# A change to a kernel

A Trainium2 kernel in Tile. Each change is traced through the code before it is run; then its result is given, and at the end why.

## The inputs

From the reference program:

~~~python
D_MODEL = 1024
BATCH = 1
SEQ = 256
DEPTH = 4
N_MIXERS = 3
N_RET_LAYERS = (DEPTH + 2) // 3
N_CONV_LAYERS = (DEPTH + 1) // 3
N_ATTN_LAYERS = DEPTH // 3
RET_QK_DIM = 256
RET_HEADS = D_MODEL // RET_QK_DIM
RET_V_DIM = 2 * RET_QK_DIM
RET_CHUNK = 128
RET_ROPE_BASE = 10000.0
RET_QK_WIDTH = RET_HEADS * RET_QK_DIM
RET_V_WIDTH = RET_HEADS * RET_V_DIM
RET_IN_WIDTH = 2 * RET_QK_WIDTH + 2 * RET_V_WIDTH
CONV_WIDTH = 31
CONV_PAD = (CONV_WIDTH - 1) // 2
ATTN_HEAD_DIM = 64
ATTN_HEADS = D_MODEL // ATTN_HEAD_DIM
DILATION_GROUPS = ((128, 1), (512, 4), (2048, 16))
N_ATTN_GROUPS = len(DILATION_GROUPS)
ATTN_IN_WIDTH = N_ATTN_GROUPS * 3 * ATTN_HEADS * ATTN_HEAD_DIM
ROPE_THETA = 500000.0
ROT_DIM = ATTN_HEAD_DIM // 4
FFN_HIDDEN = -(-8 * D_MODEL // (3 * 256)) * 256
RMS_EPS = 1e-6
LN_EPS = 1e-5
MASK_VALUE = -1e30
DEPTH_2 = 2
N_META = 16
EPS = 1e-6
A_HEADS = 4
A_WIDTH = D_MODEL
A_HEAD_DIM = A_WIDTH // A_HEADS
A_CHUNK = 64
B_WIDTH = D_MODEL
B_BLOCKS = 8
def setup_inputs(seed=0):
    out = dict(first_inputs(seed))
    for name, value in second_inputs(seed + 1).items():
        if name != "x":
            out[name + "_2"] = value
    return out
def setup_inputs(seed=0):
    import zlib
    import numpy as np
    out = dict(_drawn_inputs(seed))
    spreads = {}
    factors = {'mlstm_norm_2': 4.501,
     'lru_conv_b_2': 8.0,
     'lru_b_r_2': 200.0,
     'lru_b_i_2': 64.0,
     'c_lambda_2': 8.0,
     'c_subln_2': 20.739,
     'norm_mlp_2': 2.836,
     'lru_w_r_2': 3.277}
    for name, (base, spread) in spreads.items():
        noise = np.random.default_rng([zlib.crc32(name.encode()), seed]).standard_normal(out[name].shape)
        drawn = base * np.exp(spread * noise) if base else spread * noise
        out[name] = __import__('jax').numpy.asarray(drawn.astype(out[name].dtype))
    for name, factor in factors.items():
        out[name] = (out[name] * factor).astype(out[name].dtype)
    return out
~~~

## The kernel

This version passes the check below. Parts that the changes do not touch are left out, as marked.

~~~python
import math
from collections import deque
from contextlib import ExitStack, contextmanager
import numpy as np
import concourse.bacc as bacc
import concourse.bass as bass
import concourse.tile as tile
from concourse import mybir
from concourse.bass_utils import run_bass_kernel_spmd
F32 = mybir.dt.float32
F32R = mybir.dt.float32r
BF16 = mybir.dt.bfloat16
AF = mybir.ActivationFunctionType
ALU = mybir.AluOpType
PSUM = bass.MemoryType.PSUM
# ... lines 16 to 49 left out
    f = np.float32
    c = {}
    c["ident"] = np.eye(128, dtype=f)
    c["ones"] = np.ones((128, 128), f)
    s = np.arange(128)
    c["tri"] = (s[:, None] <= s[None, :]).astype(f)
    inv = (1.0 / (f(10000.0) ** np.linspace(0.0, 1.0, 128, dtype=f))).astype(f)
    ang = inv[:, None] * np.arange(S, dtype=f)[None, :]
    c["rcs"] = np.stack([np.cos(ang), np.sin(ang)], 1).astype(f)
    m = np.arange(128)[:, None, None] + 128 * np.arange(2)[None, :, None]
    n = np.arange(S)[None, None, :]
    c["dp"] = np.stack([np.maximum(n - m, 0), np.maximum(m - n, 0)], 1).astype(f)
    inv = (f(500000.0) ** (-np.arange(0, 16, 2, dtype=f) / 16)).astype(f)
    perm = np.array([16 * a + 4 * i + j for j in range(4) for i in range(4) for a in range(16)])
    c["acs"] = _rope_rows(inv, perm.astype(f))
    c["ccs"] = _rope_rows(inv, np.arange(T2, dtype=f))
    mk = np.zeros((128, 2, 512), f)
    for qt in range(2):
        tq = perm[128 * qt:128 * qt + 128]
        mk[:, qt, 0:256] = np.where(np.abs(tq[:, None] - perm[None, :]) <= 64, 0.0, BIG)
        for g, dil in ((1, 4), (2, 16)):
            mk[:, qt, 128 + 128 * g:256 + 128 * g] = np.where(
                tq[:, None] % dil == tq[None, :] % dil, 0.0, BIG)
    c["amask"] = mk
    c["m32"] = (s[:, None] // 4 == np.arange(32)[None, :]).astype(f)
    c["cmask"] = np.where(s[None, :] <= s[:, None], 0.0, BIG).astype(f)
    return {k: np.ascontiguousarray(v.reshape(128, -1)) for k, v in c.items()}
def _rope_rows(inv, pos):
    f = np.float32
    ang = inv[:, None] * pos[None, :]
    cs, sn = np.cos(ang).astype(f), np.sin(ang).astype(f)
    out = np.zeros((128, 2, pos.size), f)
    out[:, 0] = 1.0
    for b in (0, 64):
        out[b:b + 8, 0] = cs
        out[b + 8:b + 16, 0] = cs
        out[b:b + 8, 1] = -sn
        out[b + 8:b + 16, 1] = sn
    return out
CSH = {k: v.shape[1] for k, v in shape_consts().items()}
SHUF = [(i + 8) % 16 if i < 16 else i for i in range(32)]
NBLK_TOTAL = 5768
LRU_B = 4
UW, RW = S + 31, S + 28
W2 = 320
class Bank:
    def __init__(self, t, name):
        self.t, self.name = t, name
    def __getitem__(self, k):
        return self.t[k]
class Times:
    def __init__(self):
        self.written = {}
    @staticmethod
    def span(ap):
        steps = [list(d) for d in ap.ap]
        o = ap.offset % steps[0][0] if steps[0][0] else ap.offset
        return o, o + sum((n - 1) * st for st, n in steps[1:] if st > 0) + 1
    def write(self, ap, t):
        a, b = self.span(ap)
        w = self.written.setdefault(ap.tensor.name, [])
        w[:] = [x for x in w if not (a <= x[0] and x[1] <= b)]
        w.append((a, b, t))
    def read(self, ap):
        w = self.written.get(ap.tensor.name)
        if not w:
            return 0.0
        a, b = self.span(ap)
        return max((x[2] for x in w if x[0] < b and a < x[1]), default=0.0)
class Engine:
    TABLE = {AF.Exp: 1, AF.Silu: 2, AF.Sigmoid: 3, AF.Sqrt: 4, AF.Gelu_apprx_tanh: 5, AF.Ln: 6}
    def __init__(self, kern, engine, kind):
        self.kern, self.engine, self.kind = kern, engine, kind
        self.clock = 0.0
        self.table = 0
    def cost(self, name, out, ins, args, more):
        n = out.free_size()
        if name in ("activation", "tensor_reduce", "tensor_tensor_reduce"):
            n = max([n] + [i.free_size() for i in ins])
        psum = any(i.space == PSUM for i in ins)
# ... lines 130 to 145 stand in the diff
            k = self.kern
            ap = [x for x in list(args) + list(kw.values()) if isinstance(x, bass.AP)]
            outs = [kw[x] for x in ("out", "accum_out") if x in kw]
            if "out" not in kw:
                outs.append(args[0])
            ins = [x for x in ap if not any(x is o for o in outs)]
            t = max([self.clock, k.lead * k.now] + [k.times.read(x) + 0.12 for x in ins])
            t += self.cost(name, outs[0] if "out" in kw else args[0], ins, list(args) + list(kw.values()), "accum_out" in kw)
            self.clock = t
            for o in outs:
                k.times.write(o, t)
            for x in ins:
                if x.space == PSUM:
                    tag = x.tensor.name.split("_")[0]
                    k.bank_free[tag] = max(k.bank_free.get(tag, 0.0), t)
            return f(*args, **kw)
        return call
class Kern:
    def __init__(self, nc, tc, ctx, ap, stop_after=None):
        self.nc, self.tc, self.ap = nc, tc, ap
        self.stop_after = stop_after
        P = lambda name, bufs, **kw: ctx.enter_context(tc.tile_pool(name=name, bufs=bufs, **kw))
        self.cp = P("const", 1)
        self.rawp = P("raw", 3)
        self.hip = P("hi", 7)
        self.lop = P("lo", 7)
        self.bk = P("bk", 1)
        self.sm = P("sm", 6)
        self.psp = P("ps", 1, space=PSUM)
        self.free = deque(f"b{i}" for i in range(8))
        self.keys = []
        self.nblk = 0
        self.q_hi, self.q_lo, self.raw = {}, {}, {}
        self.n_dma = 0
        self.n_split = 0
        self.nq = ap["w"].shape[0] * 2
        self.bg = []
        self.locks = {}
        self.now = 0.0
        self.times = Times()
        self.bank_free = {}
        self.ve, self.sc, self.gp = (Engine(self, e, n) for e, n in
                                     ((nc.vector, "v"), (nc.scalar, "s"), (nc.gpsimd, "g")))
        self.idle = False
        self.keep = 2
        self.feeder = None
        self.hold = -1
        self.lg = None
        self.lead = 1
    @contextmanager
    def phase(self, nhid):
        with ExitStack() as e:
            P = lambda name, bufs: e.enter_context(self.tc.tile_pool(name=name, bufs=bufs))
            self.hidp, self.wk, self.w1 = P("hid", max(nhid, 1)), P("wk", 2), P("w1", 1)
            self.keep = 2
            yield
    PD, PS = 5, 4
    def _load(self, n):
        t = self.rawp.tile([128, 2048], F32, name="raw", tag="raw")
        for a in range(n):
            c = slice(2048 // n * a, 2048 // n * (a + 1))
            self.nc.sync.dma_start(out=t[:, c], in_=self.ap["w"][self.n_dma][:, c])
        self.raw[self.n_dma] = t.rearrange("p (a b) -> p a b", a=2)
        self.n_dma += 1
    def _advance(self, q):
        while self.n_dma < self.nq // 2 and self.n_dma * 2 <= q + self.PD:
            self._load(1)
        while self.n_split < self.nq and self.n_split <= q + min(self.PS, q + 1):
            i = self.n_split
            src = self.raw[i // 2][:, i % 2]
            hi = self.hip.tile([128, 1024], F32R, name="hi", tag="hi")
            lo = self.lop.tile([128, 1024], F32R, name="lo", tag="lo")
            n = 2 if i == 0 else 1
            for a in range(n):
                c = slice(1024 // n * a, 1024 // n * (a + 1))
                self.sc.copy(hi[:, c], src[:, c])
                self.ve.tensor_tensor(lo[:, c], src[:, c], hi[:, c].bitcast(F32), ALU.subtract)
            self.q_hi[i], self.q_lo[i] = hi, lo
            if i % 2:
                self.raw.pop(i // 2)
            self.n_split += 1
    def blk(self, name, layer, r0, c0, n=1):
        q, pos = divmod(self.nblk, 8)
        assert pos + n <= 8
        if pos == 0:
            if self.nblk != self.hold:
                self._advance(q)
            self.q_hi.pop(q - 2, None)
            self.q_lo.pop(q - 2, None)
        for j in range(n):
            self.keys.append((name, layer, r0, c0 + 128 * j))
        self.nblk += n
        a, b = pos * 128, (pos + n) * 128
        return self.q_hi[q][:, a:b], self.q_lo[q][:, a:b]
    def pe(self, out, ins, cost):
# ... lines 241 to 247 stand in the diff
        n = rhs.shape[-1]
        if cost is not None:
            pass
# ... lines 251 to 257 stand in the diff
        self.nc.tensor.matmul(out, lhsT, rhs, start=start, stop=stop, skip_group_check=True)
    def tr(self, out, in_, ident):
        self.pe(out, (in_,), 0.11)
        self.nc.tensor.transpose(out, in_, ident)
    def w(self, *aps):
        return max([self.times.read(x.t if isinstance(x, Bank) else x) for x in aps]) + 0.05 - self.now
    def mmB(self, out, w, xk, start, stop):
        hi, lo = w
        xh, xl = xk
        self.mm(out, hi, xh, start, False)
        self.mm(out, hi, xl, False, False)
        self.mm(out, lo, xh, False, stop)
        self.pump()
    def mmA(self, out, w, xk, start, stop):
        hi, lo = w
        xh, xl = xk
        self.mm(out, xh, hi, start, False)
        self.mm(out, xh, lo, False, False)
        self.mm(out, xl, hi, False, stop)
        self.pump()
    def warm(self, n):
        w = self.q_hi[(self.nblk - 1) // 8]
        b = self.bank()
        for _ in range(n):
            self.nc.tensor.matmul(b[:, :S], w[:, :128], w[:, :S], start=True, stop=True, skip_group_check=True)
        self.rel(b)
    def bank(self):
        while not self.free:
            self.force()
        n = self.free.popleft()
        return Bank(self.psp.tile([128, 512], F32, name=n, tag=n), n)
    def rel(self, *banks):
        for b in banks:
            self.free.append(b.name)
    def need(self, n, keep=None):
        while len(self.free) < n + (0 if self.idle else self.keep if keep is None else keep):
            yield 0.3
        yield max(self.bank_free.get(b, 0.0) for b in list(self.free)[:n]) - self.now
        while len(self.free) < n:
            yield 0.3
        return [self.bank() for _ in range(n)]
    def lock(self, name, most=1):
        while self.locks.get(name, 0) >= most:
            yield 0.2
        self.locks[name] = self.locks.get(name, 0) + 1
    def unlock(self, name):
        self.locks[name] -= 1
    def spawn(self, gen, after=0.0):
        item = [gen, self.now + after]
        self.bg.append(item)
        return item
    def _step(self, item):
        try:
            wait = next(item[0]) or 0.0
            item[1] = self.now + wait
        except StopIteration:
            self.bg.remove(item)
    def pump(self):
        for item in list(self.bg):
            if item in self.bg and item[1] <= self.now:
                self._step(item)
    def force(self):
        assert self.bg
        self.idle = True
        item = min(self.bg, key=lambda i: i[1])
        self.now = max(self.now, item[1])
        self._step(item)
        self.idle = False
    def until(self, cond):
        n = 0
        while not cond():
            self.force()
            n += 1
            assert n < 10000
    def drain(self):
        self.until(lambda: not self.bg)
    def const(self, name, pool=None):
        t = (pool or self.w1).tile([128, CSH[name]], F32, name="c_" + name, tag="c_" + name)
        self.nc.scalar.dma_start(out=t, in_=self.ap["c_" + name])
        return t
# ... lines 338 to 437 left out
    def rms_stat(self, srcs, tiles, ps, w=None):
# ... lines 439 to 461 left out
    def bcast(self, rs, tiles, ps, o=0):
# ... lines 463 to 499 left out
        ps, = yield from self.need(1, 0)
# ... lines 501 to 683 left out
        ps = self.bank()
# ... lines 685 to 719 left out
    def retention(self, i, j):
# ... lines 721 to 788 left out
        def core(h):
            yield from self.lock("core")
# ... lines 791 to 801 left out
            at = self.w1.tile([128, 2, S], F32, name="at", tag="t1")
# ... lines 803 to 857 left out
            self.unlock("core")
# ... lines 859 to 878 left out
        self.post_begin(f"n{i}1", 4)
        for c in range(KD):
            for k in range(12, 16):
                self.out_mm(c, self.blk("ret_w_out", j, k * 128, c * 128), yk[k], False, k == 15)
            self.post_chunk(c)
    def ffn(self, i):
        nc = self.nc
        self.lead = 1
        hid = {}
        def evac(u, b):
            yield from self.wait_R()
            yield from self.lock("evac", 3)
            t = self.wk.tile([128, 2, S], F32, name="t1", tag="t1", bufs=3)
            pv = b[:, :2 * S].rearrange("p (a t) -> p a t", a=2)
            self.ve.tensor_tensor(t, pv, self.R[:, None, :S].to_broadcast([128, 2, S]), ALU.mult)
            self.rel(b)
            yield self.w(t)
            sg = self.wk.tile([128, S], F32, name="sg", tag="sg", bufs=3)
            self.sc.activation(sg, t[:, 0], AF.Silu)
            yield self.w(sg)
            h = self.wk.tile([128, S], F32, name="hf", tag="hf", bufs=3)
            self.ve.tensor_tensor(h, sg, t[:, 1], ALU.mult)
            hid[u] = self.splitp(h, S)
            self.unlock("evac")
        def w_in(k, u, g):
            return "ffn_w_in", i, k * 128, g * FF + u * 128
        B = [self.bank() for _ in range(4)]
        self.start_norm(S, TOK1)
        self.kouter(S, [(B[u], g * S, g == 0) for u in range(4) for g in range(2)],
                    lambda k, m: w_in(k, m // 2, m % 2))
        for u in range(4):
            self.spawn(evac(u, B[u]))
        if i == 0:
            self.spawn(self.ab_setup())
        def unit(u):
            p = self.bank()
            for g in range(2):
                for k in range(KD):
                    self.mmB(p[:, g * S:(g + 1) * S], self.blk(*w_in(k, u, g)), self.xk(k, S, u % 8 == 0), k == 0, k == KD - 1)
            self.spawn(evac(u, p))
        def out(u, c, last=False):
            self.out_mm(c, self.blk("ffn_w_out", i, u * 128, c * 128), hid[u], u == 0, last)
        nout = 0
        unit(4)
        self.out_alloc()
        for u in range(5, NU):
            unit(u)
            for _ in range(2 if u - nout > 3 else 1):
                self.until(lambda: nout in hid)
                for c in range(KD):
                    out(nout, c)
                nout += 1
        while nout < NU - 3:
            self.until(lambda: nout in hid)
            for c in range(KD):
                out(nout, c)
            nout += 1
        self.until(lambda: NU - 1 in hid)
        self.post_begin(f"n{i}3", NU - nout)
        for c in range(KD):
            for u in range(nout, NU):
                out(u, c, u == NU - 1)
            self.post_chunk(c)
    COPY, TAP = 4.0, 3.5
    def conv(self, i, j):
        nc = self.nc
        self.lead = 0
        cv = self.w1.tile([128, KD, S], F32, name="cv", tag="cv")
        K = self.w1.tile([128, S], F32, name="shift", tag="shift")
        self.bg_out = self.cp.tile([128, 8], F32, name="bg_out")
        self.ones256 = self.cp.tile([128, 1], F32, name="ones256")
        self.ve.tensor_tensor(self.bg_out, self.vec("cb_out", 0, 8), self.vec(f"n{i}1", 0, 8), ALU.mult)
        self.ve.memset(self.ones256, 1.0 / 256)
        m32 = self.const("m32")
        cwt = self.w1.tile([128, 256], F32, name="cwt")
        nc.scalar.dma_start(out=cwt, in_=self.ap["cwt"])
        ln, U = {}, {}
        done = set()
        def w_in(k, c, g):
            return "conv_w_in", j, k * 128, g * D + c * 128
        def evac(c, b):
            yield from self.wait_R()
            yield from self.lock("evac", 2)
            t = self.wk.tile([128, 2, S], F32, name="t1", tag="t1")
            u = self.wk.tile([128, UW], F32, name="U", tag="U", bufs=3)
            self.gp.memset(u[:, 0:15], 0.0)
            self.gp.memset(u[:, S + 15:], 0.0)
            yield self.w(b)
            pv = b[:, :2 * S].rearrange("p (a t) -> p a t", a=2)
            self.ve.tensor_tensor(t, pv, self.R[:, None, :S].to_broadcast([128, 2, S]), ALU.mult)
            self.rel(b)
            sg = self.wk.tile([128, S], F32, name="sg", tag="sg")
            yield self.w(t)
            self.sc.activation(sg, t[:, 1], AF.Sigmoid, bias=self.vec("cb_in", 8 + c))
            yield self.w(sg)
            self.ve.scalar_tensor_tensor(out=u[:, 15:15 + S], in0=t[:, 0], scalar=self.vec("cb_in", c), in1=sg,
                                         op0=ALU.add, op1=ALU.mult)
            self.unlock("evac")
            r = self.wk.tile([128, 4, RW], F32, name="cr", tag="cr", bufs=3)
            yield self.w(u) - 0.3
            x = u[:]
            ps = x.ap[0][0]
            for g in range(4):
                nc.scalar.dma_start(out=r[:, g], in_=bass.AP(x.tensor, x.offset + 32 * g * ps, [[ps, 32], [1, 4], [1, RW]]))
            self.times.write(r, max(self.now, self.times.read(u)) + self.COPY)
            U[c] = r
        COPY, TAP = self.COPY, self.TAP
        def tapw(c):
            w = self.wk.tile([128, 32, 32], F32, name="ctw", tag="ctw", bufs=3)
            self.gp.tensor_tensor(w, m32[:, None, :].to_broadcast([128, 32, 32]),
                                  cwt[:, 32 * c:32 * c + 32].unsqueeze(2).to_broadcast([128, 32, 32]), ALU.mult)
            return w
        def taps():
            ws = {c: tapw(c) for c in range(2)}
            for c in range(KD):
                while c not in U or c in (KD - 3, KD - 2) and "in" not in done:
                    yield 0.3
                yield self.w(U[c], ws[c])
                b, = yield from self.need(1)
                w = ws.pop(c)
                for q in range(8):
                    for g in range(4):
                        self.mm(b[32 * g:32 * g + 32, :S], w[:, 4 * q + g], U[c][:, g, 4 * q:4 * q + S], q == 0, q == 7,
                                TAP / 32)
                if c + 2 < KD:
                    ws[c + 2] = tapw(c + 2)
                self.spawn(combine(c, b))
                yield 0.0
        def combine(c, b):
            yield self.w(b)
            if "shift" in done:
                done.add(("shifted", c))
                self.ve.scalar_tensor_tensor(out=cv[:, c], in0=b[:, :S], scalar=self.vec("cb_dw", c), in1=K,
                                             op0=ALU.add, op1=ALU.subtract)
            else:
                self.sc.activation(cv[:, c], b[:, :S], AF.Identity, bias=self.vec("cb_dw", c))
            self.rel(b)
            done.add(("all", c))
        def stats():
            while not {("all", 0), ("all", 1)} <= done:
                yield 0.3
            yield self.w(cv[:, 0:2])
            b, = yield from self.need(1)
            self.rms_stat([cv[:, 0], cv[:, 1]], TOK1, b, self.ones256)
            mu = self.small([128, 3], "ms")
            yield self.w(b)
            self.ve.tensor_copy(mu[:, :2], b[:, :2])
            yield self.w(mu)
            self.bcast(mu, TOK1, b)
            yield self.w(b)
            self.sc.copy(K, b[:, :S])
            self.rel(b)
            yield self.w(K)
            done.add("shift")
            a1 = self.w1.tile([128, S], F32, name="a1", tag="a1")
            a2 = self.w1.tile([128, S], F32, name="a2", tag="a2")
            for c in range(KD):
                while ("all", c) not in done:
                    yield 0.2
                if ("shifted", c) not in done:
                    self.ve.tensor_tensor(cv[:, c], cv[:, c], K, ALU.subtract)
                yield self.w(cv[:, c])
                sq = self.wk.tile([128, S], F32, name="csq", tag="csq")
                if c == 0:
                    self.sc.activation(a2, cv[:, c], AF.Square)
                    continue
                self.sc.activation(sq, cv[:, c], AF.Square)
                if c < KD - 1:
                    self.gp.tensor_tensor(a1, cv[:, 0] if c == 1 else a1, cv[:, c], ALU.add)
                    yield self.w(sq)
                    self.gp.tensor_tensor(a2, a2, sq, ALU.add)
                if c == KD - 2:
                    yield self.w(a2)
                    b, = yield from self.need(1, 0)
                    self.sums(b, [a1, a2], True, False)
            self.sums(b, [cv[:, KD - 1]], False, True)
            warm = self.small([128, 1], "warm")
            self.sc.activation(warm, self.ones256, AF.Silu)
            yield self.w(sq)
            self.sums(b, [None, sq], False, True)
            self.warm(12)
            m = self.small([128, 4], "lnm")
            yield self.w(b)
            self.ve.tensor_copy(m, b[:, :4])
            q = self.small([128, 2], "lnq")
            self.ve.tensor_tensor(q, m[:, 0:2], m[:, 0:2], ALU.mult)
            self.ve.scalar_tensor_tensor(out=q, in0=m[:, 2:4], scalar=LN_EPS, in1=q, op0=ALU.add, op1=ALU.subtract)
            rs = self.small([128, 2], "lnr")
            self.gp.tensor_tensor(rs, q, self.half[:, :2], ALU.pow)
            nm = self.small([128, 2], "lnn")
            self.ve.scalar_tensor_tensor(out=nm, in0=m[:, 0:2], scalar=-1.0, in1=rs, op0=ALU.mult, op1=ALU.mult)
            yield self.w(rs)
            self.bcast(rs, TOK1, b)
            yield self.w(nm)
            self.bcast(nm, TOK1, b, S)
            self.warm(18)
            yield self.w(b)
            for k in range(KD):
                yield from self.lock("act", 2)
                self.spawn(act(k, b))
                yield 0.5
        yk = []
        def act(c, b):
            t = self.wk.tile([128, S], F32, name="hf", tag="hf")
            self.ve.tensor_tensor(t, cv[:, c], b[:, :S], ALU.mult)
            self.ve.tensor_tensor(t, t, b[:, S:2 * S], ALU.add)
            yield self.w(t)
# ... lines 1086 to 1094 left out
            self.unlock("act")
# ... lines 1096 to 1124 left out
    def attention(self, i, j):
# ... lines 1126 to 1185 left out
        def unit(c, q):
# ... lines 1187 to 1189 left out
            yield from self.lock("as", 3)
# ... lines 1191 to 1233 left out
            self.unlock("as")
# ... lines 1235 to 1309 left out
    def ab(self):
# ... lines 1311 to 1409 left out
        def core(h):
            while "em" not in G or (1, h, 1) not in st:
                yield 0.3
            yield from self.lock("core")
# ... lines 1414 to 1488 left out
            for c in range(2):
# ... lines 1490 to 1492 left out
                yield from self.lock("hid", 10)
# ... lines 1494 to 1502 left out
            self.unlock("core")
# ... lines 1504 to 1509 left out
        def rec(c, p):
            yield from self.lock("rec", 2)
# ... lines 1512 to 1518 left out
            for k in range(1, 4):
                yield self.ve.clock - self.now - 0.3
# ... lines 1521 to 1541 left out
            self.unlock("rec")
# ... lines 1543 to 1547 left out
        def rec_fin(cs):
# ... lines 1549 to 1559 left out
            for c in cs:
# ... lines 1561 to 1564 left out
                yield self.ve.clock - self.now - 0.3
# ... lines 1566 to 1569 left out
                yield self.ve.clock - self.now - 0.3
                yield from self.lock("hid", 10)
# ... lines 1572 to 1591 left out
        def partial(least):
            ready = [k for k in yk if k not in used]
            ready = ready[:5] if len(ready) >= least else []
            if 0 < len(ready) <= 13 - len(used):
                self.out2("ab_w_out_2", ready, yk, 0, None)
                used.update(ready)
                for _ in ready:
                    self.unlock("hid")
# ... lines 1600 to 1632 left out
    def mlp(self, l, gain, T):
        nc = self.nc
        hid = {}
        def evac(u, p):
            yield from self.wait_R()
            yield from self.lock("evac", 2)
# ... lines 1639 to 1647 left out
            self.unlock("evac")
# ... lines 1649 to 1665 left out
        self.out2("mlp_w2_2", list(range(16, 32)), hid, 14, gain, l, T)
    MO = 2
    NQ, NPV, NSO = 6,3,3
    def diff(self):
        nc = self.nc
        st, yk = {}, {}
        free = set(), set()
        def w_in(k, n):
            return "c_w_in_2", 0, k * 128, n[0] * 1024 + n[1] * 128
        ccs = self.const("ccs").rearrange("p (a t) -> p a t", a=2)
        cmask = self.const("cmask")
        names = [(w, h) for h in range(2) for w in range(3)]
        B = {n: self.bank() for n in names}
        self.start_norm(T2, TOKD)
        cut = lambda w: 0 if w else NM
        self.kouter(T2, [(B[n], 0, True) for n in names], lambda k, m: w_in(k, names[m]), lambda m: cut(names[m][0]))
        self.until(lambda: self.Rok)
        rs = self.rs
        qt = self.w1.tile([128, 2, S], F32, name="cqt", tag="cqt")
        kt = self.w1.tile([128, 2, T2], F32, name="ckt", tag="ckt")
        self.ve.tensor_tensor(kt, ccs, self.R[:, None, :].to_broadcast([128, 2, T2]), ALU.mult)
        self.ve.tensor_scalar(qt, kt[:, :, NM:], -0.125, None, ALU.mult)
        idb = self.w1.tile([128, 128], BF16, name="idb")
        mkb = self.w1.tile([128, 128], BF16, name="mkb")
        self.ve.tensor_copy(idb, self.ident)
        self.ve.tensor_copy(mkb, cmask)
        def keep(n, p):
            w, h = n
            T = T2 - cut(w)
            t = self.wk.tile([128, T], F32, name="cq", tag=f"p{w}", bufs=self.NQ)
            if w == 2:
                self.sc.copy(t, p[:, :T])
                self.rel(p)
            else:
                tab = (qt, kt)[w]
                sh = self.wk.tile([128, T2], F32, name="rsh2", tag="xb")[:, :T]
                t1 = self.wk.tile([128, T2], F32, name="rt12", tag="xc")[:, :T]
                self.ve.stream_shuffle(sh, p[:, :T], SHUF)
                self.ve.tensor_tensor(t1, p[:, :T], tab[:, 0], ALU.mult)
                self.rel(p)
                self.ve.tensor_tensor(sh, sh, tab[:, 1], ALU.mult)
                self.gp.tensor_tensor(t, t1, sh, ALU.add)
            st[n] = t
        def project(n):
            p = self.bank()
            o = cut(n[0])
            for k in range(KD):
                self.mmB(p[:, :T2 - o], self.blk(*w_in(k, n)), self.xtok(k, o, T2 - o, T2), k == 0, k == KD - 1)
            keep(n, p)
        NK, KO = (NM + 128, NM + 256), (0, NM + 128)
        KEYS = ((2, 0), (2, 0, 1))
        PLACE = {(0, 0): 0, (0, 1): 128, (1, 1): 256, (2, 0): 384, (2, 1): 512}
        def core(h):
            yield from self.lock("soft", self.NSO)
            q, k = st.pop((0, h)), st.pop((1, h))
            E = {}
            yield self.w(q, k)
            sp = yield from self.need(2)
            at = {}
            for tt in range(2):
                for a in range(2):
                    r = slice(64 * a, 64 * a + 64)
                    s = at[tt, a] = sp[a][:, KO[tt]:KO[tt] + NK[tt]]
                    self.mm(s, q[r, 128 * tt:128 * tt + 128], k[r, :NK[tt]], tt == 0, False)
            for tt in range(2):
                for a in range(2):
                    self.mm(at[tt, a][:, NK[tt] - 128:], idb, mkb, False, True)
            free[0].add(h)
            for tt in range(2):
                mn = self.small([128, 2], "cmn")
                den = self.small([128, 2], "cden")
                yield self.w(at[tt, 0], at[tt, 1])
                for a in range(2):
                    self.ve.tensor_reduce(out=mn[:, a:a + 1], in_=at[tt, a], op=ALU.min, axis=mybir.AxisListType.X)
                yield self.w(mn)
                for a in range(2):
                    s = self.wk.tile([128, T2], F32, name="cs", tag=f"cs{a}", bufs=2 * self.NSO)[:, :NK[tt]]
                    self.sc.activation(s, at[tt, a], AF.Exp, scale=-1.0, bias=mn[:, a:a + 1],
                                       accum_out=den[:, a:a + 1])
                    E[tt, a] = s
                E[tt] = den
            self.rel(*sp)
            pd = []
            for tt in range(2):
                rd = self.small([128, 2], "crd")
                o = self.wk.tile([128, T2], F32, name="pd", tag=f"pd{tt}")[:, :NK[tt]]
                yield self.w(E[tt], E[tt, 0], E[tt, 1])
                self.ve.reciprocal(rd, E[tt])
                self.ve.tensor_scalar(E[tt, 0], E[tt, 0], rd[:, 0:1], None, ALU.mult)
                self.ve.tensor_tensor(rd[:, 1:2], rd[:, 1:2], self.nlam, ALU.mult)
                self.ve.scalar_tensor_tensor(out=o, in0=E[tt, 1], scalar=rd[:, 1:2], in1=E[tt, 0],
                                             op0=ALU.mult, op1=ALU.add)
                pd.append(o)
                yield self.ve.clock - self.now - 0.3
            self.unlock("soft")
            yield from self.lock("pv", self.NPV)
            while (2, h) not in st:
                yield 0.3
            v = st.pop((2, h))
            yield self.w(v)
            pv, = yield from self.need(1)
            for tt, (t0, n) in enumerate(TOKD):
                self.tr(pv[:n, tt * 128:tt * 128 + 128], v[:, t0:t0 + n], self.ident)
            free[1].add(h)
            vt = self.wk.tile([128, 3, 128], F32, name="cvt", tag="cvt")
            pT = self.wk.tile([128, 640], F32, name="cpT", tag="as")
            self.gp.memset(vt[:, 2], 0.0)
            self.gp.memset(pT[:, 384:], 0.0)
            yield self.w(pv)
            for tt, (t0, n) in enumerate(TOKD):
                self.sc.activation(vt[:n, tt], pv[:n, tt * 128:tt * 128 + 128], AF.Copy, scale=rs[:n, tt:tt + 1])
            self.rel(pv)
            yield self.w(*pd)
            tp, op = yield from self.need(2)
            for (a, tt), o in PLACE.items():
                t0, n = TOKD[a]
                b, o = (tp, o) if o < 384 else (op, o - 128)
                self.tr(b[:n, o:o + 128], pd[tt][:, t0:t0 + n], self.ident)
            yield self.w(tp, op)
            self.sc.copy(pT[:, :384], tp[:, :384])
            self.sc.copy(pT[:NM, 384:], op[:NM, 256:512])
            self.rel(tp)
            ss = self.small([128, 2], "mss")
            yield self.w(pT, vt)
            for tt in range(2):
                for a in KEYS[tt]:
                    o = PLACE[a, tt]
                    self.mm(op[:, tt * 128:tt * 128 + 128], pT[:, o:o + 128], vt[:, a], a == 2, a == KEYS[tt][-1])
            yield self.w(op)
            for tt in range(2):
                junk = self.w1.tile([128, 128], F32, name="junk", tag="junk")
                self.sc.activation(junk, op[:, tt * 128:tt * 128 + 128], AF.Square, accum_out=ss[:, tt:tt + 1])
            rr = self.small([128, 2], "rr3")
            yield self.w(ss)
            self.ve.tensor_scalar(ss, ss, 1.0 / 128, EPS, ALU.mult, ALU.add)
            self.gp.tensor_tensor(rr, ss, self.half[:, :2], ALU.pow)
            yield self.w(rr)
            y = self.wk.tile([128, 2, 128], F32, name="cy", tag="cy")
            for tt in range(2):
                self.sc.activation(y[:, tt], op[:, tt * 128:tt * 128 + 128], AF.Copy, scale=rr[:, tt:tt + 1])
            self.rel(op)
            yield self.w(y)
            tp, = yield from self.need(1)
            for tt in range(2):
                self.tr(tp[:, tt * 128:tt * 128 + 128], y[:, tt], self.ident)
            hh = self.hidp.tile([128, S], F32R, name="hh", tag="hh")
            hl = self.hidp.tile([128, S], F32R, name="hl", tag="hl")
            yield self.w(tp)
            self.sc.activation(hh, tp[:, :S], AF.Copy, scale=self.sub2)
            yield self.w(hh)
            self.ve.scalar_tensor_tensor(out=hl, in0=tp[:, :S], scalar=self.sub2, in1=hh.bitcast(F32),
                                         op0=ALU.mult, op1=ALU.subtract)
            self.rel(tp)
            yk[h] = (hh, hl)
            self.unlock("pv")
        for n in names:
            keep(n, B[n])
        self.spawn(core(0))
        self.spawn(core(1))
        order = []
        for h in range(2, 8 + self.MO):
            if h < 8:
                order += [(0, h), (1, h)]
            if h - self.MO >= 2:
                order.append((2, h - self.MO))
        for w, h in order:
            self.until(lambda: h < self.NQ or h - self.NQ in free[w // 2])
            project((w, h))
            if w == 1:
                self.spawn(core(h))
        self.out2("c_w_out_2", list(range(8)), yk, 6, "mlp1", T=S)
    def final(self):
        nc = self.nc
        acc, sq, xf = self.f_acc, self.f_sq, self.f_x
        ps = self.bank()
        self.rms_stat([acc[:, :S], sq[:, :S]], TOK1, ps)
        self.warm(8)
        _, rs = self.rms_root(TOK1, EPS, ps)
        self.bcast(rs, TOK1, ps)
        for c in range(0, KD, 2):
            o = xf[c // 2]
            self.ve.tensor_tensor(o, o, ps[:, None, :S].to_broadcast([128, 2, S]), ALU.mult)
            (nc.sync, nc.scalar)[c // 2 % 2].dma_start(out=self.ap["out"][:, c:c + 2], in_=o)
    def dump(self):
        self.nc.sync.dma_start(out=self.ap["out"], in_=self.X[:, :, NM:])
    def build(self):
        self.setup()
        stop = self.stop_after
        with self.tc.tile_pool(name="bk1", bufs=1) as self.bk1:
            for i in range(4):
                self.layer1(i)
                if stop == i:
                    return self.dump()
        with self.phase(10):
            self.ab()
            self.drain()
        if stop == 4:
            return self.dump()
        with self.phase(20):
            self.mlp(0, "mix1", T2)
            self.drain()
# ... lines 1867 to 1941 left out
~~~

## The check

Each version is built for the chip and then run in the instruction-level simulator with its race detector on. The run must end, and the outputs must be finite and agree with the reference within bounds. A version can fail by a data race, a semaphore race, a deadlock, NaN or inf, wrong values, a read of memory that it has not written, or a refusal by the build. The simulator fills memory that was never written with NaN and refuses most reads of bytes that still belong to an earlier tile. Tile gives a tile its slot at its first write; tiles of one tag take their slots in the order in which the code first writes them, while other ready work may be reordered; a deadlock over slots is found when the kernel is built.

## Change 1, to the kernel above

~~~diff
--- before.py
+++ after.py
@@ -130,16 +130,16 @@
         ptr = sum(i.free_size() == 1 for i in ins)
         if self.kind == "v":
             fast = name in ("tensor_copy", "tensor_scalar") and not psum
-            return 0.068 + n / (1920 if fast else 960) + 0.06 * ptr
+            return 0.15 + n / (1920 if fast else 960) + 0.06 * ptr
         if self.kind == "s":
-            t = (0.05 if psum else 0.1) + n / 1200 + 0.09 * (ptr + more)
+            t = (0.16 if psum else 0.2) + n / 1200 + 0.09 * (ptr + more)
             func = next((x for x in args if isinstance(x, AF)), None)
             tab = self.TABLE.get(func)
             if tab is not None and tab != self.table:
                 self.table = tab
                 t += 1.3
             return t
-        return 0.6 if n < 8 else 0.15 + n / 475
+        return 0.72 if n < 8 else 0.2 + n / 475
     def __getattr__(self, name):
         f = getattr(self.engine, name)
         def call(*args, **kw):
@@ -241,7 +241,7 @@
         t = max([self.now] + [self.times.read(x) + 0.1 for x in ins] +
                 [self.bank_free.get(out.tensor.name.split("_")[0], 0.0) + 0.1])
         self.now = t + cost
-        self.times.write(out, self.now + 0.06)
+        self.times.write(out, self.now + 0.17)
     def mm(self, out, lhsT, rhs, start, stop, cost=None):
         if isinstance(out, Bank):
             out = out.t
@@ -251,7 +251,7 @@
         elif rhs.dtype == F32:
             cost = 4 * max(n, 64) / 2400 if n > 8 else 0.2
         elif rhs.dtype == F32R:
-            cost = max(n, 256) / 2400
+            cost = 0.229 if n > 272 else 0.1235 if n > 256 else 0.1135
         else:
             cost = max(n, 64) / 2400
         self.pe(out, (lhsT, rhs), cost)
~~~

### Trace

1. The diff, in order.
- Hunk 1, `Engine.cost`: the fixed terms rise, vector 0.068 to 0.15, scalar 0.05/0.1 to 0.16/0.2, gpsimd 0.6 to 0.72 and 0.15 to 0.2. It touches `Engine.clock`, `times.write` and `bank_free`.
- Hunk 2, `pe`: an output counts as written at `now + 0.17`, not `now + 0.06`.
- Hunk 3, `mm`: the F32R cost becomes a three-step value and moves `self.now`.
- No instruction, operand, shape, tag, `bufs` or semaphore is edited.

2. Do these numbers reach the chip? `call` ends in `return f(*args, **kw)` and `mm` in `nc.tensor.matmul(out, lhsT, rhs, ...)`; neither passes a cost. The numbers feed `self.w`, `need`, `pump` and `force`, so they alter the order in which generators emit instructions and which bank `free.popleft()` returns. Tile derives its waits from that order, so the hazards are emission order, slot lifetimes and the Python scheduler.

3. Hunk 3 by hand. n = 128 and n = 256: 0.1067 becomes 0.1135. n = 272: 0.1133 becomes 0.1235. n = 320: 0.1333 becomes 0.229. n = 512: 0.2133 becomes 0.229. Every branch is positive, so `now` still advances, and an `mmB` at n = 256 moves it at least 0.34 against 0.32. Producers finish later by 0.05 to 0.12 per instruction.

4. Can a consumer be emitted before its producer? In `ffn`, `out` follows `self.until(lambda: nout in hid)`. The tail has `until(NU - 1 in hid)` and then reads `hid[NU-3]` and `hid[NU-2]`. Three `evac` may hold the lock. Each waits on `self.w(t)` then `self.w(sg)`; engine clocks are monotone in emission order and `pump` walks `bg` in spawn order. An evac that takes the lock earlier emits `t` earlier, hence `sg` and `h` earlier. Overtaking needs two evacs polling the lock together, with the later one due first; a miss would be a KeyError at build. This is possible only in a narrow timing, since each `unit` has 3 matmuls for each of 16 `mmB` calls, about 5.4 time units, between spawns.

5. The `conv` branch that depends on time. `combine` tests `"shift" in done` and adds `("shifted", c)` in the same step as its write; otherwise `stats` subtracts `K` under `if ("shifted", c) not in done`, after `("all", c)`. For c = 0, 1 the shift cannot exist yet, so `stats` subtracts; for c = 2..7 exactly one of the two subtracts. `sc.copy(K, ...)` is emitted before `done.add("shift")`, so `K` is written before either read.

6. Slots in `conv`. Tag `ctw`, 3 slots: `tapw(0)`, `tapw(1)`, then `tapw(c + 2)` after the matmuls that read `w` of c; at most c+1 and c+2 are unread. Tag `cr`, 3 slots: `U[c+3]` reuses the slot of `U[c]`, read by the `taps` matmuls. Chunks 5 and 6 wait for `"in"`; chunks 5, 6, 7 fit the three slots if chunk 4 has been emitted, and an earlier DMA merely waits for its slot. Whether that wait closes a cycle depends on where the evacs are spawned, in lines 1096 to 1124, which are left out.

7. Slots in `diff`. `p0`, `p1`, `p2` have 6 slots and `project` is gated by `h - self.NQ in free[w // 2]`, set after the reads are emitted. `cs{a}` has `2 * NSO` = 6 slots for 3 holders of `soft` times 2 `tt`. Tags `pd{tt}`, `cvt`, `as` and `cy` have the pool's 2 slots while `NPV` = 3 and `pd` outlives `unlock("soft")`. Could head h+2 write `pd0` on VectorE ahead of the transposes that read head h's `pd0`? Those need `v` of head h, projected after (1, h+2) for h ≥ 2. `keep` for w = 2 uses `sc.copy`, and the transposes are on TensorE, so VectorE can stall until they run, unless TensorE first needs vector work behind the stalled write (the `lo` split). The projection of (2, h) directly follows `spawn(core(h+2))` and lasts about 24 × 0.12 = 3 units, shorter than the matmul, reduce, exp, reciprocal chain, which the change lengthens. The exposure shrinks, though it is not closed by a count.

8. PSUM banks. `rel` always follows the emitted last read, for example `self.rel(b)` after `tensor_tensor(t, pv, ...)`, and a new `tile` on the one-slot tag waits for that release. In `core`, `sp` and `tp, op` are held by one head until `rel`, so no foreign `start` matmul clears the written-bits of an open group, a fault the Trainium skill ("PSUM — Partial Sum Buffer") describes. `need` rechecks `len(self.free) < n` before `bank()`. Bank starvation: holders of `need(2)` release before asking again, and `idle` drops the reserve.

9. Numerics. `partial` groups by readiness, which only reorders fp32 sums; its callers are left out, as are `retention`, `attention` and `ab`.

10. Weighing. No fault is certain. The possible ones are a slot deadlock at build from the new interleaving (steps 6, 7), then a build error in step 4. The riskiest access is the `pd{tt}` write with 2 slots, limited by `lock("soft", self.NSO)` and by the longer chain before it. Most value-bearing orders rest on flags and locks, not times, so the version is expected to pass.

Verdict before the run: it passes the check (chance of passing: 77 in 100).

### Result

The version deadlocked.

~~~text
DeadlockException: Deadlock detected!
Tile raw_24588 (needed by I-24589, InstDMACopy from kernel.py::207) is waiting for a slot of tag 'raw' (without tag= or offset=, a tile's tag is its name) of pool 'raw' (bufs=3); all of that tag's slots are held by raw_24081, raw_24273, raw_24414.
Tile pd_24199 (needed by I-24214, InstTensorScalarPtr from kernel.py::161) is waiting for a slot of tag 'pd0' of pool 'wk' (bufs=2); all of that tag's slots are held by pd_24026, pd_24065.
Tile b5_24316 (needed by I-24320, InstMatmult from kernel.py::261) is waiting for a slot of tag 'b5' (without tag= or offset=, a tile's tag is its name) of pool 'ps' (bufs=1); all of that tag's slots are held by b5_24239.
If the tiles on a line above must be live at the same time, raise bufs= for their tag or give some of them another tag.
  line 1935, in kernel: keys = build(nc, {k: a.shape for k, a in c.items()}, NBLK_TOTAL)
  line 1927, in build: with tile.TileContext(nc) as tc, ExitStack() as ctx:
~~~

## Trying a fix

Step 7 raised this fault: pd_24199 (`pd0`, I-24214) lacks a slot while pd_24026 and pd_24065 hold both, so raw_24588 and b5_24316 stall too. A repair must emit a holder's transposes before the third write; `cvt`, `as` and `cy`, two slots under `NPV` = 3, share the slip.

~~~diff
--- before.py
+++ after.py
@@ -1666,5 +1666,5 @@
         self.out2("mlp_w2_2", list(range(16, 32)), hid, 14, gain, l, T)
     MO = 2
-    NQ, NPV, NSO = 6,3,3
+    NQ, NPV, NSO = 6,2,3
     def diff(self):
         nc = self.nc
@@ -1746,4 +1746,5 @@
                 E[tt] = den
             self.rel(*sp)
+            yield from self.lock("pd", 2)
             pd = []
             for tt in range(2):
@@ -1782,4 +1783,5 @@
                 b, o = (tp, o) if o < 384 else (op, o - 128)
                 self.tr(b[:n, o:o + 128], pd[tt][:, t0:t0 + n], self.ident)
+            self.unlock("pd")
             yield self.w(tp, op)
             self.sc.copy(pT[:, :384], tp[:, :384])
~~~

At most two heads hold `pd` tiles whose transposes are not yet emitted, and at most two are inside `pv`, so each two-slot tag is reused only after its old reads are in program order. No memory is added. Score banks are released before the new lock. The new risk is a changed interleaving: a generator waiting on `pd` keeps `soft`, and another phase may hide a second slot fault. Holders need values that the main loop can still project, so passing is likely. Chance of passing: 80 in 100.

The patched version passed the check.

The run confirms that the patch cures the fault in the build; the patched version was not run on a chip. The change's numbers stay. The `pd` lock gives up a third head with live `pd` tiles; `NPV` = 2 gives up a third head inside `pv`. No run tested `NPV` = 2 alone, so the slip on `cvt`, `as` and `cy` is not proven. The "must" in "A repair must emit a holder's transposes before the third write" is too strict: the message also offers a larger `bufs=` for the tag, which no run tried. In `conv`, `evac` unlocks before the last reads of `U` and `cr`.

## Why change 1 failed

A tile waits until its tag has a free slot; the rule is Tile's, and the message states it. A `pd` tile is first written under `lock("soft", self.NSO)`, which admits 3, and is last read after that lock is released, while the tag has 2 slots. Before the change no lock bounded live `pd` tiles either. Only the cost estimates kept the emission order workable.

A wait for a slot is a deadlock only if the reads that would free the slot wait in turn for the stalled write. The likely cycle is that VectorE stands at the `pd0` write, that the reads which would free b5_24239 are queued behind it, and that the instruction waiting for `b5` on TensorE is itself one of the `pd` transposes (line 261 is the transpose in `tr`). The message names the waiting tiles but not these orders, so this path is inferred.

On a chip. The build stops while the instructions are being ordered, so no program exists and nothing reaches a chip.

The trace in hindsight. Step 7 reached the tile and left it open: "The exposure shrinks, though it is not closed by a count." "Shrinks" is false: the kernel with the old costs built, and with the new costs the build deadlocked on this tag. The step timed only the projection of `v` (24 × 0.1235, about 3, correct) and assumed that the `pd` transposes follow soon after. The printed code puts `lock("pv")`, `need(1)`, the `vt` activations and `need(2)` in between. Outside `force`, `need(2)` demands 2 + `keep` free banks, which is 4 while `keep` is 2.

Step 7 tried only the `lo` split as closing edge. Step 8 took "waits for that release" as safe, though a bank wait stands in the message.

Step 10 is false in "limited by `lock("soft", self.NSO)`". That lock admits 3 against 2 slots and is released before the reads. The "longer chain before it", named there as a second limit, did not hold the third write back either.

The numbers of steps 3 and 4 recount correctly. Step 4's `ffn` lines and step 6's `conv` lines remain in the patched version, which passed.

To carry over. When a change alters the cost estimates that decide emission order among generators, compare each tag's slots with the lock that spans a tile from first write to last read. A tag such as `pd0`, with 2 slots and neither such a lock nor another gate on its reuse, may depend on the old timing alone. A missing lock is not yet a deadlock: look for the edge that closes the cycle, one-slot PSUM tags included.
